# A change to a kernel

A Trainium2 kernel in raw Bass. Each change is traced through the code before it is run; then its result is given, and at the end why.

## The inputs

From the reference program:

~~~python
D_MODEL = 2048
BATCH = 1
SEQ = 256
DEPTH = 2
CHUNK = 64
Q_BLOCK = 128
N_A = DEPTH // 2
N_B = DEPTH - N_A
PLE_DIM = 256
RMS_EPS = 1e-6
NEG_INF = -1e30
SB_HEAD_DIM = 128
SB_HEADS = D_MODEL // SB_HEAD_DIM
SB_WIDTH = SB_HEADS * SB_HEAD_DIM
QK_NOPE_DIM = 128
QK_ROPE_DIM = 64
V_HEAD_DIM = 128
MLA_HEADS = D_MODEL // V_HEAD_DIM
Q_LORA_RANK = D_MODEL // 4
KV_LORA_RANK = D_MODEL // 4
MLA_WIDTH = MLA_HEADS * V_HEAD_DIM
QK_HEAD_DIM = QK_NOPE_DIM + QK_ROPE_DIM
ROPE_THETA = 10000.0
DEPTH_2 = 1
MIX_WIDTH = D_MODEL
ATTN_WIDTH = MIX_WIDTH // 2
CONV_WIDTH = MIX_WIDTH - ATTN_WIDTH
N_HEADS = 8
HEAD_DIM = ATTN_WIDTH // N_HEADS
QK_DIM = HEAD_DIM // 2
CONV_K = 3
D_FF = ((8 * D_MODEL + 3 * 256 - 1) // (3 * 256)) * 256
N_BUCKETS = 32
MAX_DISTANCE = 128
NORM_EPS = 1e-6
SUBLN_EPS = 1e-5
IN_COLS = 3 * ATTN_WIDTH + 3 * CONV_WIDTH
_drawn_inputs = setup_inputs
def setup_inputs(seed=0):
    out = dict(first_inputs(seed))
    for name, value in second_inputs(seed + 1).items():
        if name != "x":
            out[name + "_2"] = value
    return out
def setup_inputs(seed=0):
    import zlib
    import numpy as np
    out = dict(_drawn_inputs(seed))
    spreads = {}
    factors = {'lambda_q2_2': 8.0,
     'lambda_k2_2': 8.0,
     'subln_gain_2': 31.068,
     'conv_norm_gain_2': 22.538,
     'norm_ffn_post_2': 2.675,
     'lambda_q1_2': 64.0,
     'lambda_k1_2': 8.0}
    for name, (base, spread) in spreads.items():
        noise = np.random.default_rng([zlib.crc32(name.encode()), seed]).standard_normal(out[name].shape)
        drawn = base * np.exp(spread * noise) if base else spread * noise
        out[name] = __import__('jax').numpy.asarray(drawn.astype(out[name].dtype))
    for name, factor in factors.items():
        out[name] = (out[name] * factor).astype(out[name].dtype)
    return out
~~~

## The kernel

This version passes the check below. Parts that the changes do not touch are left out, as marked.

~~~python
import itertools
import math
from collections import deque
from contextlib import ExitStack
from dataclasses import dataclass, field
import numpy as np
import concourse.bass as bass
from concourse import mybir
F32 = mybir.dt.float32
F32R = mybir.dt.float32r
BF16 = mybir.dt.bfloat16
ALU = mybir.AluOpType
ACT = mybir.ActivationFunctionType
AX = mybir.AxisListType
P = 128
S = 256
D = 2048
KD = D // P
ROWS = [("pre0", 16), ("pre1", 16), ("mixpre", 16), ("post0", 16), ("post1", 16), ("kv", 16), ("mixpost", 16),
        ("ffnpre", 16), ("ffnpost", 16), ("ckv", 4), ("cq", 4), ("cw0", 8), ("cw1", 8), ("cw2", 8), ("cn", 8),
        ("sub", 1)]
GCOL = {n: sum(r for _, r in ROWS[:i]) for i, (n, r) in enumerate(ROWS)}
NROW2 = sum(r for _, r in ROWS) - P
NRAW = 3
NSPL = 4
AHEAD = 4
CH = 1024
CONST = ["ident", "flip", "tri", "ones", "perm", "mask", "cos", "sin", "negones"]
CW = {"cos": 256, "sin": 256}
NCST = sum(CW.get(n, P) for n in CONST)
OUTB = ((0, 4), (4, 4), (8, 4), (12, 2), (14, 2))
OUTB2 = ((0, 4), (4, 2), (6, 4), (10, 4), (14, 2))
RESB = ((0, 1), (1, 1)) + tuple((c, 2) for c in range(2, KD, 2))
YPARTS = ((0, 0, 1024), (0, 1024, 2048), (1, 0, 1024), (1, 1024, 1536), (1, 1536, 2048))
APART = (("mixpost", 7),)
XPARTS = ((0, 2), (2, 4), (4, 6), (6, 8), (8, 12), (12, 16))
QBLOCKS = ((0, P), (P, 384))
class Signals:
    def __init__(self):
        self.count, self.when, self.final = {}, {}, False
    def begin(self, final):
        self.count, self.final = {}, final
    def ev(self, sem, *names, by=1):
        n = self.count.get(sem, 0) + by
        self.count[sem] = n
        for name in names:
            self.when[name] = (sem, n)
        return sem, by
    def now(self, sem):
        return sem, self.count.get(sem, 0)
    def at(self, *name):
        return self.when[name] if self.final else None
class Waits:
    def __init__(self, e):
        self.e, self.seen = e, {}
    def wait_ge(self, *tokens):
        for token in tokens:
            if token is not None and self.seen.get(token[0], 0) < token[1]:
                self.seen[token[0]] = token[1]
                self.e.wait_ge(*token)
class Blank:
    def _none(self, *a, **kw):
        return self
# ... lines 64 to 97 left out
    def pairs(self):
        return (self.nt + 1) // 2
    def width(self, p):
        return min(2, self.nt - 2 * p)
class Plan:
    def __init__(self):
        self.steps, self.made = [], set()
        self.fg, self.bg = deque(), deque()
        self.groups, self.chunks = {}, []
        self.bank = {}
        self.ring = 0
        self.split = self.split_lo = 0
    def put(self, kind, *args, makes=()):
        self.steps.append((kind, *args))
        self.made.update(makes)
# ... lines 113 to 125 left out
    def drain(self, queue):
        while queue:
            self.turn(queue)
    def need(self, name):
        while name not in self.made:
            if not self.fg and not self.bg:
                raise ValueError(f"nothing makes {name}")
            self.turn(self.fg)
            if name not in self.made:
                self.turn(self.bg)
    def take(self, n):
        b = self.ring
        self.ring = (b + n) % 6
        return [(b + i) % 6 for i in range(n)]
    def splits(self, upto):
        while self.split <= min(upto, self.total - 1):
            self.put("split_hi", self.split)
            self.split += 1
        while self.split_lo <= min(upto - 1, self.total - 1):
            self.put("split_lo", self.split_lo)
            self.split_lo += 1
    def begin(self, g, banks=None):
        nb = 2 if g.natural else (g.nt + 1) // 2 * (1 if g.one else 2)
        g.banks = banks or self.take(nb)
        g.bank_war = {b: self.bank.get(b) for b in g.banks}
        if g.name in self.groups:
            raise ValueError(f"two groups named {g.name}")
        self.groups[g.name] = g
    def feed(self, g):
# ... lines 155 to 160 left out
        else:
            parts = [(0, len(ks) * w, g.src[ks[0] * P:(ks[-1] + 1) * P, g.c0:g.c0 + w]
                      .rearrange("(c p) n -> p c n", p=P))]
        i = len(self.chunks)
        self.chunks.append((parts, len(ks) * w))
        g.chunks.append(i)
        self.splits(i + AHEAD - 1)
        for k in ks:
            self.need((*g.x, k))
        self.put("chunk", i, g.name, ci, ks, 0)
        self.turn(self.bg)
        self.put("chunk", i, g.name, ci, ks, 1)
        self.turn(self.fg)
        self.turn(self.bg)
    def rest(self, g):
        while g.fed < len(g.kts):
            self.feed(g)
    def dense(self, g, banks=None):
        self.begin(g, banks)
        self.rest(g)
    def evict(self, g):
        kind = "nat" if g.natural else "tmp" if g.tmp else "evict"
        self.put(kind, g.name)
        for b in g.banks:
            self.bank[b] = ("free", g.name, 0 if g.natural else g.banks.index(b) // (1 if g.one else 2))
    def last_chunk(self):
        return ("used", len(self.chunks) - 1)
def build(nc, a, cst, onehot, gains, lams, out):
    ctx = ExitStack()
    with ctx:
        BASE = 16512
        pos = [BASE]
        def at_(name, shape, dt, off):
            return nc.alloc_sbuf_tensor_at(name, shape, dt, offset=off)
        def sb(name, shape, dt=F32):
            n = int(np.prod(shape[1:])) * (2 if dt == BF16 else 4)
            t = at_(name, shape, dt, pos[0])
            pos[0] += (n + 31) // 32 * 32
            return t
        xT = sb("xT", [P, KD, S])
        H = sb("H", [P, KD, 2 * S], F32R)
        R1 = pos[0]
        O = at_("O", [P, KD, 2 * S], F32R, R1)
        SL = [R1 + 32768 + 18432 * s for s in range(2)]
# ... lines 205 to 209 left out
        T = at_("T", [P, KD, S], F32, SL[0])
        PP = at_("PP", [P, KD, S], F32, SL[1])
        RAWL = {"ckv": at_("RAWL0", [P, 4, S], F32, SL[1]), "cq": at_("RAWL1", [P, 4, S], F32, SL[0])}
        GC = at_("GC", [P, 4, S], F32, SL[0] + 12288)
        CT = [at_(f"CT{m}", [P, 4, S], F32, SL[1 - m] + 12288 * (1 - m)) for m in range(2)]
        XNAT = at_("XNAT", [P, 2, D], F32, BASE + 16384)
        GROW = at_("GROW", [P, D], F32, BASE + 32768)
        ACTS = at_("ACTS", [P, 24, 2 * S], F32R, R1)
        T2 = at_("T2", [P, 2, D], F32, R1 + 49152)
        SG = at_("SG", [P, 4, S], F32, R1 + 65536)
        XN = at_("XN", [P, 2, D], F32, SL[0])
        GN = at_("GN", [P, 2, P], F32, SL[1])
        OH = at_("OH", [32, 384], F32, SL[1] + 1024)
        RB = at_("RB", [32, 8], F32, SL[1] + 2560)
        MR = at_("MR", [1, 384], F32, SL[1] + 2592)
        BV = at_("BV", [8, 384], F32, SL[1] + 4128)
        LM = at_("LM", [1, 4, 64], F32, SL[1] + 5664)
        LP = at_("LP", [1, 2, 64], F32, SL[1] + 6688)
        LS = at_("LS", [1, 8], F32, SL[1] + 7200)
        NG = at_("NG", [P, 2, P], F32, SL[1] + 7232)
        pos[0] = R1 + 69632
        L1 = pos[0]
        CKV = sb("CKV", [P, 4, 2 * S], F32R)
        CQ = sb("CQ", [P, 4, 2 * S], F32R)
        RT = at_("RT", [P, 8, S], F32, L1)
        KR = sb("KR", [P, S])
        PN = sb("PN", [P, 2, S])
        RAW = sb("RAW", [P, NRAW, CH])
        WH = sb("WH", [P, NSPL, CH], F32R)
        WL = sb("WL", [P, NSPL, CH], F32R)
        CS = sb("CS", [P, NCST])
# ... lines 241 to 246 left out
        GAIN = sb("GAIN", [P, 256])
        NLAM = sb("NLAM", [P, 3])
        EPS = sb("EPS", [P, 1])
        TMP = [sb(f"TMP{i}", [P, 2, S]) for i in range(2)]
        SQ = sb("SQ", [P, 2, S])
        ACC = sb("ACC", [P, 2, S])
        RSX = sb("RSX", [P, S])
        RS = sb("RS", [P, S])
        RC = sb("RC", [P, 2])
# ... lines 256 to 259 left out
        SUMS = sb("SUMS", [P, 2, P], F32R)
        RV, RW = SQ[:, 0, :], SQ[:, 1, :]
        SM = sb("SM", [P, 16])
        TMPG = [sb(f"TMPG{i}", [P, 2, S]) for i in range(2)]
        if pos[0] > 229344:
            raise ValueError(f"SBUF over by {pos[0] - 229344}")
        ps = ctx.enter_context(nc.psum_tensor("ps", [P, 8, 512], F32))
        bvd = nc.dram_tensor("bvd", (8, 384), F32, kind="Internal").ap()
        def sem(name):
            return ctx.enter_context(nc.semaphore(name))
        dense_done, turned, summed_sq, attended = sem("dense_done"), sem("turned"), sem("summed_sq"), sem("attended")
        hi_ready, copied, x_high, squared, act_att = (sem(n) for n in ("hi_ready", "copied", "x_high", "squared",
                                                                      "act_att"))
        lo_ready, evicted, x_low, added, dve_att, small = (sem(n) for n in ("lo_ready", "evicted", "x_low", "added",
                                                                            "dve_att", "small"))
# ... lines 275 to 277 left out
        landed = {n: sem(f"in_{n}") for n in in_names}
        out_done = sem("out_done")
        sig = Signals()
        ev, at, now = sig.ev, sig.at, sig.now
        def gain(name, c, n=1):
            return GAIN[:, GCOL[name] + c:GCOL[name] + c + n]
        def bc(ap, n=2):
            return ap.unsqueeze(1).broadcast_to([P, n, ap.shape[-1]])
        def backwards(ap):
            dims = [list(d) for d in ap.ap]
            step, n = dims[-1]
            return bass.AP(ap.tensor, ap.offset + step * (n - 1), dims[:-1] + [[-step, n]])
        def halves(ap):
            return ap.rearrange("p (b n) -> p b n", b=2)
        def goal(g, p):
            if g.tmp:
                return TMPG[g.tmp0 + p][:, :, :]
            dst = g.dst[:, 2 * p:2 * p + g.width(p), :]
            return backwards(dst) if g.back else dst
        def blocks_of(norm):
            return OUTB2 if norm == "mixpost" else OUTB
        def apart_block(norm):
            i = LASTSQ[norm]
            return next(f"out2_{n_}" for n_, (t0, _) in enumerate(blocks_of(norm)) if t0 == 2 * i)
        def tiles(t, c):
            return t[:, c:c + 2, :]
        LASTSQ = {"pre0": 7, "post0": 7, "kv": 7, "ckv": 1, "cq": 1, "post1": 7, "mixpre": 7, "conv": 3,
                  "mixpost": 7, "ffnpre": 7}
        NDIM = {"ckv": 512, "cq": 512, "conv": 1024}
        def ordered(total):
            pl = Plan()
            pl.total = total
            K16 = list(range(KD))
            def task(*units):
                return deque(u if isinstance(u, tuple) else (None, u) for u in units)
            def do(kind, *args, makes=(), frees=(), bank=()):
                def unit():
                    pl.put(kind, *args, *[pl.bank.get(b) for b in bank], makes=makes)
                    for b, name in frees:
                        pl.bank[b] = name
                return unit
            def both(*units):
                def unit():
                    for u in units:
                        u()
                return unit
            def xfetch(c):
                return do("xfetch", c, makes=[("xcopy", c)], bank=[4 + c // 2 % 2],
                          frees=[(4 + c // 2 % 2, ("xcopy", c))])
            def xgain(c):
                return do("xgain", c, makes=[("h0", c), ("h0", c + 1)])
            def square(norm, i):
                return do("square", norm, i, makes=[("sq", norm, i)])
            def addsq(norm, i):
                return do("addsq", norm, i)
            def rstd(norm, cols=False, b=6):
                units = [do("ones", norm, b, bank=[b], frees=[(b, ("rs", norm))]), do("rstd", norm, b,
                                                                                      makes=[("rs", norm)])]
                return units
            def rcols(norm):
                return do("rcols", norm, bank=[7], frees=[(7, ("rc", norm))], makes=[("rc", norm)])
            pl.put("idle", 2, "first")
            do("gain0", bank=[7], frees=[(7, ("gain0",))])()
            pl.put("idle", 3, "first")
            xfetch(0)()
            pl.put("idle", 2, "first")
            xfetch(2)()
            pl.put("idle", 4, "first")
            xgain(0)()
            pl.splits(1)
            xgain(2)()
            pl.bg.append(task(xfetch(4)))
            units = [both(xfetch(c + 2), xgain(c)) if c + 2 < KD else xgain(c) for c in range(4, KD, 2)]
            units += [square("pre0", 0)]
            units += [both(square("pre0", i), addsq("pre0", i)) for i in range(1, 7)]
            units += [both(square("pre0", 7), addsq("pre0", 7), do("mark", makes=[("sqx",)]))]
            pl.fg.append(task(*units))
            setup = [(("sqx",), None), None, both(*rstd("pre0")), None, None, None, rcols("pre0"),
                     do("gain1", bank=[7], frees=[(7, ("gain1",))]), do("consts"),
# ... lines 357 to 361 left out
            def att_a(p):
                h0 = 2 * p
                return task(
                    do("a_scores", p, bank=[6, 7]), do("a_exp", p), None, do("a_soft", p), do("a_split", p), None, None,
                    do("a_cum", p), None, None,
                    do("a_pv", p, makes=[("pv", "A", p)]),
                    (("g", "A", p // 2), do("gated", "A", p, frees=[(6, ("ogate", "A", p)), (7, ("ogate", "A", p))])),
                    do("gated_low", "A", p, makes=[("o0", h0), ("o0", h0 + 1)]))
            w = a["w_in_a"][0]
            h = ("h0",)
            def head(name, c0, dst, war, **kw):
                g = Group(name, w, c0, 4, K16, H, h, dst=dst, war=war, **kw)
                pl.dense(g)
                pl.evict(g)
# ... lines 376 to 426 left out
            def residual(norm, war, made):
                units = []
                for n_, (c, n) in enumerate(RESB):
                    u = [do("res", norm, c, n, war)]
                    if n_:
                        c0, n0 = RESB[n_ - 1]
                        u.append(do("res_low", norm, c0, n0, makes=[(*made, c0 + q) for q in range(n0)]))
                    units.append(both(*u))
                units.append(do("res_low", norm, KD - 2, 2, makes=[(*made, KD - 2), (*made, KD - 1)]))
                return units
# ... lines 437 to 441 left out
                def pp(m, banks=None):
                    g = Group(f"pp{l}_{m}", wpp, 512 * m, 4, [0, 1], CQ, ("ptile", l), dst=PP[:, 4 * m:4 * m + 4, :],
                              war=(("pv", "AB"[l], 7),), one=True)
                    pl.dense(g, banks)
                    return g
# ... lines 447 to 462 left out
                def gated(m):
                    pl.evict(gates[m])
                    pl.put("sigm", l, m)
                    made = [[(nextnorm, 4 * m + 2 * n_ + q) for q in range(2)] for n_ in range(2)]
                    war = pl.o_read if l else pl.h_read
                    pl.fg.append(task(do("gupd", l, m), do("next", l, m, 0, war, makes=made[0]),
                                      do("next", l, m, 1, war, makes=[*made[1], ("next", l, m, 1)])))
# ... lines 470 to 504 left out
            def kr_view(j, k):
                if j:
                    return []
                src = a["w_dkv"][k * P:(k + 8) * P, 512:576].rearrange("(a p) b -> p a b", p=P)
                return [(r0, None, src) for r0 in (0, 64)]
# ... lines 510 to 519 left out
            def att_b(p):
                h0 = 2 * p
                j = p // 2
                return task(
                    (("rope", j), do("b_scores", p, bank=[6, 7])), do("b_soft", p), None, do("b_prob", p), None,
                    do("b_turn", p), None, do("b_pv", p, makes=[("pv", "B", p)]),
                    (("g", "B", j), do("gated", "B", p, pl.hkv_read,
                                       frees=[(6, ("ogate", "B", p)), (7, ("ogate", "B", p))])),
                    do("gated_low", "B", p, makes=[("o1", h0), ("o1", h0 + 1)]))
# ... lines 529 to 534 left out
                def groupb(name, src, xs, x, dst, kts=K4, **kw):
                    g = Group(f"{name}b{j}", src, kw.pop("c0", 512 * j), kw.pop("nt", 4), kts, xs, x, dst=dst, **kw)
                    pl.dense(g)
                    pl.evict(g)
                def group_g():
                    groupb("g", a["w_in_b"][0], O, ("hb",), gT[s], kts=K16, c0=512 + 512 * j, norm="kv", silu=True,
                           war=war)
                    pl.made.add(("g", "B", j))
# ... lines 543 to 548 left out
                def vq(jj, k, j=j):
                    return [(jj * 512, 512, w_uq[k * P:(k + 1) * P, 4 * j:4 * j + 4, 0:128])]
                def vr(jj, k, j=j):
                    return [(jj * 256, 256, w_uq[k * P:(k + 1) * P, 4 * j:4 * j + 4, 128:192])]
# ... lines 553 to 567 left out
            def att_c(hd):
                return task(
                    do("c_scores", hd, bank=[6, 7]), do("c_bias", hd), do("c_soft", hd), None, do("c_prob", hd), None, None, None,
                    do("c_turn", hd), None,
                    do("c_pv", hd, makes=[("pv", "C", hd)], frees=[(6, ("ccopy", hd))]),
                    None, do("c_ones", hd), do("c_rstd", hd, frees=[(7, ("cvar", hd))]),
                    do("c_norm", hd, pl.xs_read), do("c_low", hd, makes=[("o2", hd)]))
            def block2(name, c0, **kw):
                g = Group(name, w, c0, 4, K16, H, h, norm="mixpre", **kw)
                pl.dense(g)
                pl.need(("rs", "mixpre"))
                return g
# ... lines 580 to 619 left out
            def up(f, f0):
                tiles_ = ("a24",) if f0 else ("a", 0)
                ups = [do("up", f, n_, f - f0, acts_war) for n_ in range(2)]
                low = [do("up_low", f, n_, f - f0, makes=[(*tiles_, 4 * f + 2 * n_ + q) for q in range(2)]
                          + ([("up", f, 1)] if n_ else [])) for n_ in range(2)]
                pl.fg.append(task(ups[0], both(ups[1], low[0]), low[1]))
# ... lines 626 to 685 left out
        INRSX = ("pre0", "kv", "mixpre", "ffnpre")
        XHIGH = {"post0": O, "post1": O, "mixpost": H}
        def normed(norm):
            return RSX if norm in INRSX else RS
        def sq_source(norm, i):
            if norm == "pre0":
                return tiles(xT, 2 * i), ("xcopy", 2 * i)
            if norm in ("post0", "post1", "mixpost"):
                out_ = {"post0": "out0_", "post1": "out1_", "mixpost": "out2_"}[norm]
                n_, t0 = next((n_, t0) for n_, (t0, nt) in enumerate(blocks_of(norm)) if t0 <= 2 * i < t0 + nt)
                return tiles(T, 2 * i), ("sum", f"{out_}{n_}", i - t0 // 2)
            if norm == "kv":
                return tiles(xT, 2 * i), ("xnew", 0, 2 * i)
            if norm == "mixpre":
                return tiles(xT, 2 * i), ("xnew", 1, 2 * i)
            if norm in ("ckv", "cq"):
                return tiles(RAWL[norm], 2 * i), ("ready", norm, i)
            if norm == "conv":
                return tiles(CT[i // 2], 2 * (i % 2)), ("cmix", i // 2, i % 2)
            return tiles(xT, 2 * i), ("xres", "mixpost", max(2 * i, 1))
        def slot_of(kind, p):
            return (p // 2) % 2, 2 * (p % 2)
        def rope_tiles(which):
            return [KR[:, :]] if which == "kr" else [qR[which % 2][:, i, :] for i in range(2)]
        def tensor_engine(e):
            pe = Waits(e)
            def mm(o, l, r, start=False):
                return e.matmul(o, l, r, start=start, stop=True, skip_group_check=True)
            def idle(n, when):
                l, r = (TMPG[1][:, 0, 0:P], TMPG[1][:, 1, 0:P]) if when == "first" else (C["ones"], C["cos"][:, 0:P])
                for _ in range(n):
                    mm(ps[:, 6 if when == "first" else 7, S:384], l, r, True)
            def tr(o, i):
                idn = C["ident"] if i.shape[0] == P else C["ident"][0:i.shape[0], 0:i.shape[0]]
                return e.transpose(o, i, idn)
# ... lines 721 to 774 left out
            def pv(kind, slot, vi, nb, p):
                for j in range(nb):
                    vc = (vi + j) * P
                    mm(ps[:, 6 + j, P:S], Vn[slot][:, 1, vc:vc + P], F1[:, j, S:384], True)
                    m = mm(ps[:, 6 + j, 0:S], Vn[slot][:, 0, vc:vc + P], F1[:, j, 0:S])
                m.then_inc(*ev(attended, ("pv", kind, p)))
            def turn(j):
                tr(ps[:, 6 + j, 0:P], F2[:, j, 0:P])
                tr(ps[:, 6 + j, P:S], F2[:, j, P:S])
                return tr(ps[:, 6 + j, S:384], F2[:, j, S:384])
            for kind, *args in steps:
                if kind == "chunk":
                    chunk(*args)
                elif kind == "ones_acc":
                    norm, b, war = args
                    pe.wait_ge(at(*war) if war else None, at("in", "cst"), at("acc", norm, LASTSQ[norm] - 1))
                    mm(ps[:, b, 0:S], C["ones"], ACC[:, 0, :], True)
                    mm(ps[:, b, 0:S], C["ones"], ACC[:, 1, :])
# ... lines 793 to 795 left out
                        pe.wait_ge(at("zeros",))
                    idle(n, when)
                elif kind == "gain0":
                    pe.wait_ge(at("in", "ident"), at("in", "gain0"))
                    tr(ps[:, 7, 0:P], GN[:, 0, :]).then_inc(*ev(turned, ("tgain0",)))
                elif kind == "xfetch":
                    c, war = args
                    b = 4 + c // 2 % 2
                    part = next(m for m, (c0, c1) in enumerate(XPARTS) if c0 <= c < c1)
                    pe.wait_ge(at("in", f"x{part}"), at(*war) if war else None)
                    for j in range(2):
                        for t in range(2):
                            m = tr(ps[:, b, j * S + t * P:j * S + (t + 1) * P], XN[:, t, (c + j) * P:(c + j + 1) * P])
                    m.then_inc(*ev(turned, ("xt", c)))
                elif kind == "ones":
                    norm, b, war = args
                    i = LASTSQ[norm]
                    apart = (norm, i) in APART
                    if not apart:
                        pe.wait_ge(at(*war) if war else None, at("in", "cst"), at("acc", norm, i))
                        pe.wait_ge(at("folded", norm))
                        mm(ps[:, b, 0:S], C["ones"], ACC[:, 0, :], True).then_inc(*ev(summed_sq, ("ones", norm)))
                    else:
                        pe.wait_ge(at("sqhalf", norm))
                        mm(ps[:, b, 0:S], C["ones"], SQ[:, 0, :])
                        pe.wait_ge(at("sq", norm, i))
                        mm(ps[:, b, 0:S], C["ones"], SQ[:, 1, :]).then_inc(*ev(summed_sq, ("ones", norm)))
                        idle(18, norm)
                elif kind == "rcols":
# ... lines 825 to 827 left out
                    tr(ps[:, 7, 0:P], rs[:, 0:P])
                    tr(ps[:, 7, P:S], rs[:, P:S]).then_inc(*ev(turned, ("trc", norm)))
                elif kind == "gain1":
                    pe.wait_ge(at(*args[0]), at("in", "gain1"))
                    tr(ps[:, 7, 0:NROW2], GN[0:NROW2, 1, :]).then_inc(*ev(turned, ("tgain1",)))
                elif kind == "biasrow":
                    pe.wait_ge(at(*args[0]), at("in", "oh"), at("in", "rb"), at("in", "mr"))
# ... lines 835 to 935 left out
        def scalar_engine(e):
            ac = Waits(e)
            table = [0]
            def act(o, i, f, **kw):
                need = 1 if f in (ACT.Exp, ACT.Ln) else 2 if f in (ACT.Silu, ACT.Sigmoid) else table[0]
                if need == 1 and table[0] != 1:
                    e.preload_act_table_set("natural_log_exp_and_others")
                table[0] = need
                return e.activation(o, i, f, **kw)
            def exp_table():
                if table[0] != 1:
                    e.preload_act_table_set("natural_log_exp_and_others")
                    table[0] = 1
            sq_free, acc_free = [None], [None]
            def softmax_exp(b0, n, scale, p, kind):
                for j in range(n):
                    for q, (c0, c1) in enumerate(QBLOCKS):
                        cc = 2 * q + j
                        m = e.activation(F2[:, j, c0:c1], ps[:, b0 + j, c0:c1], ACT.Exp, bias=SM[:, 4 + cc:5 + cc],
                                         scale=scale, accum_out=SM[:, 8 + cc:9 + cc])
                m.then_inc(*ev(act_att, ("exps", kind, p)))
            for kind, *args in steps:
# ... lines 958 to 962 left out
                elif kind in ("evict", "tmp"):
# ... lines 964 to 966 left out
                    for p in range(g.pairs):
# ... lines 968 to 972 left out
                        if g.one:
                            act(dst, ps[:, b, :].rearrange("p (a b) -> p a b", a=2), ACT.Copy).then_inc(
                                *ev(copied, ("free", g.name, p), ("ready", g.name, p)))
                            continue
                        act(dst, ps[:, b:b + n, S:2 * S], ACT.Copy).then_inc(*ev(copied, ("half", g.name, p)))
                    if g.silu:
                        for p in range(g.pairs):
# ... lines 980 to 987 left out
                        ac.wait_ge(at("rc", g.norm))
                        act(g.dst[:, 0, :], ps[:, b, :], ACT.Copy, scale=RC[:, 0:1])
                        m = act(g.dst[:, 1, :], ps[:, b + 1, :], ACT.Copy, scale=RC[:, 1:2])
                    else:
                        m = act(g.dst[:, :, :], ps[:, b:b + 2, :], ACT.Copy)
                    m.then_inc(*ev(copied, ("free", g.name, 0), ("ready", g.name, 0)))
                elif kind == "xfetch" and args[0] >= 4:
                    c = args[0]
                    ac.wait_ge(at("xt", c))
                    act(tiles(xT, c), ps[:, 4 + c // 2 % 2, :].rearrange("p (j s) -> p j s", j=2), ACT.Copy).then_inc(
                        *ev(x_high, ("xcopy", c)))
                elif kind == "xgain":
                    c, = args
                    ac.wait_ge(at("xcopy", c), at("gain0",))
                    act(H[:, c, 0:S], xT[:, c, :], ACT.Copy, scale=gain("pre0", c))
                    act(H[:, c + 1, 0:S], xT[:, c + 1, :], ACT.Copy, scale=gain("pre0", c + 1)).then_inc(
                        *ev(x_high, ("xhi", "h0", c)))
                elif kind == "square" and (args[0], args[1]) in APART:
                    norm, i = args
                    g = groups[apart_block(norm)]
                    ac.wait_ge(at("full", g.name, 0), at(*sq_free[0]))
                    act(SQ[:, 0, :], ps[:, g.banks[0], 0:S], ACT.Square).then_inc(*ev(squared, ("sqhalf", norm)))
                    ac.wait_ge(at("full", g.name, 1))
                    act(SQ[:, 1, :], ps[:, g.banks[1], 0:S], ACT.Square).then_inc(*ev(squared, ("sq", norm, i)))
                elif kind == "square":
                    norm, i = args
                    src, ready = sq_source(norm, i)
                    dst = SQ if i else ACC
                    ac.wait_ge(at(*ready), at(*sq_free[0]) if i and sq_free[0] else None,
                               at(*acc_free[0]) if not i and acc_free[0] else None)
                    act(dst[:, :, :], src, ACT.Square).then_inc(
# ... lines 1019 to 1021 left out
                elif kind == "rstd":
                    norm, b = args
                    rs = normed(norm)
                    exp_table()
                    ac.wait_ge(at("ones", norm), at("eps",))
                    act(RW, ps[:, b, 0:S], ACT.Ln, scale=1.0 / NDIM.get(norm, D), bias=EPS[:, :]).then_inc(
                        *ev(squared, ("ln", norm)))
# ... lines 1029 to 1061 left out
                elif kind == "gated":
                    which, p = args[0], args[1]
                    OB = {"A": O, "B": H}[which]
# ... lines 1065 to 1194 left out
        def scalar_loads(e):
            e.dma_start(GN[:, 0, :], gains[0:P, :]).then_inc(*ev(landed["gain0"], ("in", "gain0"), by=16))
        def vector_engine(e):
            dv = Waits(e)
            def tt(o, x, y, op):
                return e.tensor_tensor(o, x, y, op)
            def stt(o, x, s, y, op0, op1):
                return e.scalar_tensor_tensor(out=o, in0=x, scalar=s, in1=y, op0=op0, op1=op1)
            def ts(o, x, s1, op0, s2=None, op1=None):
                if op1 is None:
                    return e.tensor_scalar(o, x, s1, None, op0)
                return e.tensor_scalar(o, x, s1, s2, op0, op1)
            def newton(o, v, w, done):
                stt(w, o, -0.5, o, ALU.mult, ALU.mult).then_inc(*ev(small))
                dv.wait_ge(now(small))
                tt(w, w, v, ALU.mult).then_inc(*ev(small))
                dv.wait_ge(now(small))
                stt(o, w, 1.5, o, ALU.add, ALU.mult).then_inc(*ev(small, done))
            def low_of(dst, c, name, n, *events):
                for j in range(n):
                    m = stt(dst[:, c + j, S:2 * S], xT[:, c + j, :], gain(name, c + j),
                            dst[:, c + j, 0:S].bitcast(F32), ALU.mult, ALU.subtract)
                m.then_inc(*ev(x_low, *events))
            def sum_squares(norm, i):
                tt(ACC[:, :, :], ACC[:, :, :], SQ[:, :, :], ALU.add).then_inc(*ev(added, ("acc", norm, i)))
                if i == LASTSQ[norm] and (norm, i) not in APART:
                    dv.wait_ge(now(added))
                    tt(ACC[:, 0, :], ACC[:, 0, :], ACC[:, 1, :], ALU.add).then_inc(*ev(added, ("folded", norm)))
            def softmax_max(b0, n, scale, p, kind):
                dv.wait_ge(now(dve_att))
                e.tensor_reduce(SM[:, 0:n], ps[:, b0:b0 + n, 0:P], AX.X, ALU.max)
                e.tensor_reduce(SM[:, 2:2 + n], ps[:, b0:b0 + n, P:384], AX.X, ALU.max).then_inc(*ev(dve_att))
                dv.wait_ge(now(dve_att))
                ts(SM[:, 4:8], SM[:, 0:4], -scale, ALU.mult).then_inc(*ev(dve_att, ("negmax", kind, p)))
            def softmax_sum(p, kind):
                dv.wait_ge(at("exps", kind, p))
                e.reciprocal(SM[:, 12:16], SM[:, 8:12]).then_inc(*ev(dve_att))
                dv.wait_ge(now(dve_att))
            e.memset(TMPG[1][:, :, :], 0.0).then_inc(*ev(small, ("zeros",)))
            e.memset(EPS[:, :], 1e-6).then_inc(*ev(small, ("eps",)))
            for kind, *args in steps:
# ... lines 1236 to 1241 left out
                elif kind in ("evict", "tmp"):
# ... lines 1243 to 1255 left out
                    if g.norm:
                        dv.wait_ge(at("rs", g.norm))
                        for p, dst in enumerate(dsts):
                            dv.wait_ge(at("sum", g.name, p))
                            stt(dst, dst, g.scale, bc(RSX[:, :]), ALU.mult, ALU.mult).then_inc(
                                *ev(evicted, ("scaled", g.name, p), *([] if g.silu else [("ready", g.name, p)])))
                    elif g.scale != 1.0:
                        pass
                elif kind == "late_scale":
                    g, norm, silu = groups[args[0]], args[1], args[2]
                    dv.wait_ge(at("rs", norm))
                    for p in range(g.pairs):
                        dst = TMPG[g.tmp0 + p][:, :, :] if g.tmp else g.dst[:, 2 * p:2 * p + 2, :]
                        dv.wait_ge(at("sum", g.name, p))
                        stt(dst, dst, g.scale, bc(RSX[:, :]), ALU.mult, ALU.mult).then_inc(
                            *ev(evicted, ("scaled", g.name, p), *([] if silu else [("ready", g.name, p)])))
                elif kind == "gain0":
                    dv.wait_ge(at("tgain0",))
                    e.tensor_copy(GAIN[:, 0:P], ps[:, 7, 0:P]).then_inc(*ev(small, ("gain0",)))
                elif kind == "xfetch":
                    c = args[0]
                    b = 4 + c // 2 % 2
                    if c < 4:
                        dv.wait_ge(at("xt", c))
                        e.tensor_copy(tiles(xT, c), ps[:, b, :].rearrange("p (j s) -> p j s", j=2)).then_inc(
                            *ev(x_low, ("xcopy", c)))
                elif kind == "xgain":
                    c, = args
                    dv.wait_ge(at("xhi", "h0", c), at("gain0",), at("xcopy", c))
                    low_of(H, c, "pre0", 2, ("h0", c), ("h0", c + 1))
                elif kind == "addsq":
                    norm, i = args
                    dv.wait_ge(at("sq", norm, i), at("acc", norm, i - 1))
                    sum_squares(norm, i)
                elif kind == "rstd":
                    norm, b = args
# ... lines 1292 to 1301 left out
                elif kind == "gain1":
                    dv.wait_ge(at("tgain1",))
                    e.tensor_copy(GAIN[:, P:P + NROW2], ps[:, 7, 0:NROW2]).then_inc(*ev(small, ("gain1",)))
                    dv.wait_ge(now(small))
                    ts(gain("sub", 0), gain("sub", 0), 0.8, ALU.mult).then_inc(*ev(small, ("subgain",)))
                elif kind == "consts":
                    dv.wait_ge(at("in", "ident"), at("in", "neg"), at("in", "cst"))
                    e.tensor_copy(identb[:, :], C["ident"])
                    e.tensor_copy(negb[0][:, :], NG[:, 0, :])
                    e.tensor_copy(SUMS[:, 0, :], C["tri"])
                    e.tensor_copy(SUMS[:, 1, :], C["negones"])
# ... lines 1313 to 1368 left out
                elif kind == "gated_low":
                    which, p = args
                    OB = {"A": O, "B": H}[which]
# ... lines 1372 to 1587 left out
                elif kind == "finish":
                    dv.wait_ge(at("rs", "ffnpost"), at("rowed", 3), at("dgain", 3, 1))
                    for n_, (t_, c0, c1) in enumerate(YPARTS):
                        d = T2[:, t_, c0:c1]
                        stt(d, d, RC[:, t_:t_ + 1], XNAT[:, t_, c0:c1], ALU.mult, ALU.add).then_inc(
                            *ev(added, ("y", n_)))
        def sync_engine(e):
            sp = Waits(e)
            xr = a["x"].rearrange("a (t p) d -> p (a t) d", p=P)
            def load_chunk(i):
                slot = i % NRAW
                if i >= NRAW:
                    sp.wait_ge(at("lo", i - NRAW))
                for off, n, src in chunks[i][0]:
                    dst = RAW[:, slot, off:off + n] if n else RAW[:, slot, :].rearrange(
                        "p (a b) -> p a b", b=P)[:, :, off:off + 64]
                    if n and len(src.shape) == 3:
                        dst = dst.rearrange("p (a b) -> p a b", a=src.shape[1])
                    e.dma_start(dst, src).then_inc(*ev(raw_in[slot], ("raw", i), by=16))
            e.dma_start(CS[:, 0:P], cst[:, 0:P]).then_inc(*ev(landed["ident"], ("in", "ident"), by=16))
            def load_x(m):
                c0, c1 = XPARTS[m]
                e.dma_start(XN[:, :, P * c0:P * c1], xr[:, :, P * c0:P * c1]).then_inc(
                    *ev(landed[f"x{m}"], ("in", f"x{m}"), by=16))
            for m in range(NRAW):
                load_x(m)
                load_chunk(m)
            for kind, *args in steps:
                if kind == "split_lo":
                    if args[0] + NRAW < len(chunks):
                        load_chunk(args[0] + NRAW)
                    if NRAW + args[0] < len(XPARTS):
                        load_x(NRAW + args[0])
                elif kind == "pload":
                    sp.wait_ge(at("tp", 0))
                    e.dma_start(PN[:, :, :], a["p"][1, 0].rearrange("(t p) d -> p t d", p=P)).then_inc(
                        *ev(landed["p1"], ("in", "p1"), by=16))
            y = out.rearrange("a (t p) d -> p (a t) d", p=P)
            for n_, (t_, c0, c1) in enumerate(YPARTS):
                sp.wait_ge(at("y", n_))
                e.dma_start(y[:, t_, c0:c1], T2[:, t_, c0:c1]).then_inc(*ev(out_done, ("out",), by=16))
            sp.wait_ge(at("in", "bv"), at("out",))
        def gpsimd_engine(e):
            gp = Waits(e)
            gp.wait_ge(at("in", "x5"))
            e.dma_start(CS[:, P:NCST], cst[:, P:NCST]).then_inc(*ev(landed["cst"], ("in", "cst"), by=16))
            e.dma_start(NG[:, :, :], cst[:, NCST:NCST + 2 * P].rearrange("p (a b) -> p a b", a=2)).then_inc(
                *ev(landed["neg"], ("in", "neg"), by=16))
            e.dma_start(PN[:, :, :], a["p"][0, 0].rearrange("(t p) d -> p t d", p=P)).then_inc(
                *ev(landed["p0"], ("in", "p0"), by=16))
            e.dma_start(GN[0:NROW2, 1, :], gains[P:P + NROW2, :]).then_inc(
                *ev(landed["gain1"], ("in", "gain1"), by=16))
            e.dma_start(OH[:, :], onehot[0:32, :]).then_inc(*ev(landed["oh"], ("in", "oh"), by=16))
            e.dma_start(MR[:, :], onehot[32:33, :]).then_inc(*ev(landed["mr"], ("in", "mr"), by=16))
            e.dma_start(RB[:, :], a["rel_bias_2"]).then_inc(*ev(landed["rb"], ("in", "rb"), by=16))
            e.dma_start(LM[:, :, :], lams).then_inc(*ev(landed["lm"], ("in", "lm"), by=16))
            gp.wait_ge(at("biasrow",))
            e.dma_start(bvd, BV[:, :]).then_inc(*ev(landed["bv"], ("in", "bv"), by=16))
            war = next(args[0] for kind, *args in steps if kind == "rtload")
            gp.wait_ge(at("in", "bv"), at("ptile", 1, 1), at(*war))
            for h_ in range(8):
                src = bass.AP(bvd.tensor, h_ * 384, [[1, P], [1, S]])
                e.dma_start(RT[:, h_, :], src).then_inc(*ev(landed["rt"], ("in", "rt"), by=16))
            gp.wait_ge(at("used", plan.h3_read))
            e.dma_start(GROW[:, :], bass.AP(gains.tensor, GCOL["ffnpost"] * P, [[0, P], [1, D]])).then_inc(
                *ev(landed["grow"], ("in", "grow"), by=16))
# ... lines 1654 to 1659 left out
        def _(e):
            tensor_engine(e)
        @block.vector
        def _(e):
            vector_engine(e)
        @block.scalar
        def _(e):
            scalar_loads(e)
            scalar_engine(e)
        @block.gpsimd
        def _(e):
            gpsimd_engine(e)
        @block.sync
        def _(e):
            sync_engine(e)
_INS = ["x", "p", "w_in_a", "w_out_a", "w_in_b", "w_uq", "w_out_b", "w_dkv", "w_uk", "w_uv", "w_ple_proj",
        "w_ple_gate", "w_in_2", "w_out_2", "rel_bias_2", "w_gate_2", "w_up_2", "w_down_2"]
def constants():
    f = np.float32
    i = np.arange(P)
    t = {}
    t["ident"] = np.eye(P, dtype=f)
    t["flip"] = np.eye(P, dtype=f)[::-1]
    t["tri"] = -(i[:, None] >= i[None, :]).astype(f)
    t["ones"] = np.ones((P, P), f)
    perm = np.zeros((P, P), f)
    perm[i ^ 32, i] = 1.0
    t["perm"] = perm
    t["mask"] = (i[:, None] < i[None, :]).astype(f)
# ... lines 1689 to 1695 left out
    cst = np.concatenate([t[n].astype(f) for n in CONST + ["negA", "negB"]], axis=1)
# ... lines 1697 to 1706 left out
def kernel(**inputs):
# ... lines 1708 to 1711 left out
    for name in _INS:
        v = np.ascontiguousarray(inputs[name])
        arrays[f"in_{name}"] = v
        aps[name] = nc.dram_tensor(f"in_{name}", v.shape, mybir.dt.from_np(v.dtype), kind="ExternalInput").ap()
    cst, oh = constants()
    arrays["cst"], arrays["oh"] = cst, oh
    c_ap = nc.dram_tensor("cst", cst.shape, F32, kind="ExternalInput").ap()
    o_ap = nc.dram_tensor("oh", oh.shape, F32, kind="ExternalInput").ap()
# ... lines 1720 to 1725 left out
    g_ap = nc.dram_tensor("gains", arrays["gains"].shape, F32, kind="ExternalInput").ap()
    l_ap = nc.dram_tensor("lams", arrays["lams"].shape, F32, kind="ExternalInput").ap()
    y = nc.dram_tensor("out", (1, S, D), F32, kind="ExternalOutput").ap()
# ... lines 1729 to 1732 left out
~~~

## The check

Each version is built for the chip and then run in the instruction-level simulator with its race detector on. The run must end, and the outputs must be finite and agree with the reference within bounds. A version can fail by a data race, a semaphore race, a deadlock, NaN or inf, wrong values, a read of memory that it has not written, or a refusal by the build. The simulator fills memory that was never written with NaN and refuses most reads of bytes that still belong to an earlier tile. The race detector takes semaphore waits and drains, with what follows from them, as order. Queue order serves between TensorE's matmuls and transposes, except in the row-tile case below; on another engine it does not order a compute instruction's write after an earlier compute instruction's read, whatever the distance. It also counts as data races, when nothing orders them, two engines on one PSUM bank and 32-partition quadrant, reads included; two matmuls from different row tiles of one tiling mode into one bank and quadrant; and two Pool instructions in which different Q7 cores both read or both write the same 16 partitions, the cores being counted from each operand's start partition. A wait on an engine's compute instruction covers its earlier compute instructions. Most reads of SBUF or PSUM bytes last written under another tensor's name are refused, padding included.

## Change 1, to the kernel above

~~~diff
--- before.py
+++ after.py
@@ -24,8 +24,9 @@
 NRAW = 3
 NSPL = 4
 AHEAD = 4
+NEAR = 8
 CH = 1024
-CONST = ["ident", "flip", "tri", "ones", "perm", "mask", "cos", "sin", "negones"]
+CONST = ["ident", "tri", "ones", "perm", "mask", "cos", "sin", "negones"]
 CW = {"cos": 256, "sin": 256}
 NCST = sum(CW.get(n, P) for n in CONST)
 OUTB = ((0, 4), (4, 4), (8, 4), (12, 2), (14, 2))
@@ -34,6 +35,7 @@
 YPARTS = ((0, 0, 1024), (0, 1024, 2048), (1, 0, 1024), (1, 1024, 1536), (1, 1536, 2048))
 APART = (("mixpost", 7),)
 XPARTS = ((0, 2), (2, 4), (4, 6), (6, 8), (8, 12), (12, 16))
+FIRST = (("x", 0), ("w", 0), ("x", 1), ("w", 1), ("w", 2), ("x", 2), ("x", 3))
 QBLOCKS = ((0, P), (P, 384))
 class Signals:
     def __init__(self):
@@ -137,11 +139,11 @@
         b = self.ring
         self.ring = (b + n) % 6
         return [(b + i) % 6 for i in range(n)]
-    def splits(self, upto):
+    def splits(self, upto, lag=1):
         while self.split <= min(upto, self.total - 1):
             self.put("split_hi", self.split)
             self.split += 1
-        while self.split_lo <= min(upto - 1, self.total - 1):
+        while self.split_lo <= min(upto - lag, self.total - 1):
             self.put("split_lo", self.split_lo)
             self.split_lo += 1
     def begin(self, g, banks=None):
@@ -164,7 +166,10 @@
         i = len(self.chunks)
         self.chunks.append((parts, len(ks) * w))
         g.chunks.append(i)
-        self.splits(i + AHEAD - 1)
+        if i < NEAR:
+            self.splits(i + 1, 0)
+        else:
+            self.splits(i + min(AHEAD - 1, 2 + (i - NEAR) // 2))
         for k in ks:
             self.need((*g.x, k))
         self.put("chunk", i, g.name, ci, ks, 0)
@@ -322,10 +327,10 @@
                         u()
                 return unit
             def xfetch(c):
-                return do("xfetch", c, makes=[("xcopy", c)], bank=[4 + c // 2 % 2],
-                          frees=[(4 + c // 2 % 2, ("xcopy", c))])
-            def xgain(c):
-                return do("xgain", c, makes=[("h0", c), ("h0", c + 1)])
+                return do("xfetch", c, bank=[4 + c // 2 % 2],
+                          frees=[(4 + c // 2 % 2, ("xcopy", c + 1))])
+            def xgain(c, n=2):
+                return do("xgain", c, n, makes=[("h0", c + j) for j in range(n)])
             def square(norm, i):
                 return do("square", norm, i, makes=[("sq", norm, i)])
             def addsq(norm, i):
@@ -341,13 +346,12 @@
             pl.put("idle", 3, "first")
             xfetch(0)()
             pl.put("idle", 2, "first")
+            xgain(0, 1)()
+            pl.splits(0, 0)
+            xgain(1, 1)()
             xfetch(2)()
-            pl.put("idle", 4, "first")
-            xgain(0)()
-            pl.splits(1)
-            xgain(2)()
-            pl.bg.append(task(xfetch(4)))
-            units = [both(xfetch(c + 2), xgain(c)) if c + 2 < KD else xgain(c) for c in range(4, KD, 2)]
+            pl.put("idle", 1, "first")
+            units = [xgain(2)] + [both(xfetch(c), xgain(c)) for c in range(4, KD, 2)]
             units += [square("pre0", 0)]
             units += [both(square("pre0", i), addsq("pre0", i)) for i in range(1, 7)]
             units += [both(square("pre0", 7), addsq("pre0", 7), do("mark", makes=[("sqx",)]))]
@@ -689,7 +693,7 @@
             return RSX if norm in INRSX else RS
         def sq_source(norm, i):
             if norm == "pre0":
-                return tiles(xT, 2 * i), ("xcopy", 2 * i)
+                return tiles(xT, 2 * i), ("xcopy", 2 * i + 1)
             if norm in ("post0", "post1", "mixpost"):
                 out_ = {"post0": "out0_", "post1": "out1_", "mixpost": "out2_"}[norm]
                 n_, t0 = next((n_, t0) for n_, (t0, nt) in enumerate(blocks_of(norm)) if t0 <= 2 * i < t0 + nt)
@@ -806,7 +810,8 @@
                     for j in range(2):
                         for t in range(2):
                             m = tr(ps[:, b, j * S + t * P:j * S + (t + 1) * P], XN[:, t, (c + j) * P:(c + j + 1) * P])
-                    m.then_inc(*ev(turned, ("xt", c)))
+                        if j or not c:
+                            m.then_inc(*ev(turned, ("xt", c + j)))
                 elif kind == "ones":
                     norm, b, war = args
                     i = LASTSQ[norm]
@@ -991,17 +996,17 @@
                     else:
                         m = act(g.dst[:, :, :], ps[:, b:b + 2, :], ACT.Copy)
                     m.then_inc(*ev(copied, ("free", g.name, 0), ("ready", g.name, 0)))
-                elif kind == "xfetch" and args[0] >= 4:
+                elif kind == "xfetch" and args[0]:
                     c = args[0]
-                    ac.wait_ge(at("xt", c))
+                    ac.wait_ge(at("xt", c + 1))
                     act(tiles(xT, c), ps[:, 4 + c // 2 % 2, :].rearrange("p (j s) -> p j s", j=2), ACT.Copy).then_inc(
-                        *ev(x_high, ("xcopy", c)))
+                        *ev(x_high, ("xcopy", c), ("xcopy", c + 1)))
                 elif kind == "xgain":
-                    c, = args
-                    ac.wait_ge(at("xcopy", c), at("gain0",))
-                    act(H[:, c, 0:S], xT[:, c, :], ACT.Copy, scale=gain("pre0", c))
-                    act(H[:, c + 1, 0:S], xT[:, c + 1, :], ACT.Copy, scale=gain("pre0", c + 1)).then_inc(
-                        *ev(x_high, ("xhi", "h0", c)))
+                    c, n = args
+                    ac.wait_ge(at("xcopy", c + n - 1), at("gain0",))
+                    for k in range(c, c + n):
+                        m = act(H[:, k, 0:S], xT[:, k, :], ACT.Copy, scale=gain("pre0", k))
+                    m.then_inc(*ev(x_high, ("xhi", "h0", c)))
                 elif kind == "square" and (args[0], args[1]) in APART:
                     norm, i = args
                     g = groups[apart_block(norm)]
@@ -1275,14 +1280,13 @@
                 elif kind == "xfetch":
                     c = args[0]
                     b = 4 + c // 2 % 2
-                    if c < 4:
-                        dv.wait_ge(at("xt", c))
-                        e.tensor_copy(tiles(xT, c), ps[:, b, :].rearrange("p (j s) -> p j s", j=2)).then_inc(
-                            *ev(x_low, ("xcopy", c)))
+                    for j in () if c else range(2):
+                        dv.wait_ge(at("xt", j))
+                        e.tensor_copy(xT[:, j, :], ps[:, b, j * S:(j + 1) * S]).then_inc(*ev(x_low, ("xcopy", j)))
                 elif kind == "xgain":
-                    c, = args
-                    dv.wait_ge(at("xhi", "h0", c), at("gain0",), at("xcopy", c))
-                    low_of(H, c, "pre0", 2, ("h0", c), ("h0", c + 1))
+                    c, n = args
+                    dv.wait_ge(at("xhi", "h0", c), at("gain0",), at("xcopy", c + n - 1))
+                    low_of(H, c, "pre0", n, *[("h0", c + j) for j in range(n)])
                 elif kind == "addsq":
                     norm, i = args
                     dv.wait_ge(at("sq", norm, i), at("acc", norm, i - 1))
@@ -1609,15 +1613,14 @@
                 c0, c1 = XPARTS[m]
                 e.dma_start(XN[:, :, P * c0:P * c1], xr[:, :, P * c0:P * c1]).then_inc(
                     *ev(landed[f"x{m}"], ("in", f"x{m}"), by=16))
-            for m in range(NRAW):
-                load_x(m)
-                load_chunk(m)
+            for what, m in FIRST:
+                (load_x if what == "x" else load_chunk)(m)
             for kind, *args in steps:
                 if kind == "split_lo":
                     if args[0] + NRAW < len(chunks):
                         load_chunk(args[0] + NRAW)
-                    if NRAW + args[0] < len(XPARTS):
-                        load_x(NRAW + args[0])
+                    if args[0] in (1, 2):
+                        load_x(3 + args[0])
                 elif kind == "pload":
                     sp.wait_ge(at("tp", 0))
                     e.dma_start(PN[:, :, :], a["p"][1, 0].rearrange("(t p) d -> p t d", p=P)).then_inc(
@@ -1629,10 +1632,13 @@
             sp.wait_ge(at("in", "bv"), at("out",))
         def gpsimd_engine(e):
             gp = Waits(e)
-            gp.wait_ge(at("in", "x5"))
-            e.dma_start(CS[:, P:NCST], cst[:, P:NCST]).then_inc(*ev(landed["cst"], ("in", "cst"), by=16))
+            for n_, c0 in enumerate(range(P, NCST, 2 * P)):
+                gp.wait_ge(at("lo", 8 + n_))
+                e.dma_start(CS[:, c0:min(c0 + 2 * P, NCST)], cst[:, c0:min(c0 + 2 * P, NCST)]).then_inc(
+                    *ev(landed["cst"], ("in", "cst"), by=16))
             e.dma_start(NG[:, :, :], cst[:, NCST:NCST + 2 * P].rearrange("p (a b) -> p a b", a=2)).then_inc(
                 *ev(landed["neg"], ("in", "neg"), by=16))
+            gp.wait_ge(at("lo", 14))
             e.dma_start(PN[:, :, :], a["p"][0, 0].rearrange("(t p) d -> p t d", p=P)).then_inc(
                 *ev(landed["p0"], ("in", "p0"), by=16))
             e.dma_start(GN[0:NROW2, 1, :], gains[P:P + NROW2, :]).then_inc(
@@ -1679,7 +1685,6 @@
     i = np.arange(P)
     t = {}
     t["ident"] = np.eye(P, dtype=f)
-    t["flip"] = np.eye(P, dtype=f)[::-1]
     t["tri"] = -(i[:, None] >= i[None, :]).astype(f)
     t["ones"] = np.ones((P, P), f)
     perm = np.zeros((P, P), f)
~~~

### Trace

1. The hunks, in order.
 - Constants: `NEAR = 8` is new; "flip" leaves CONST, so CS and `cst` narrow.
 - `FIRST` sets the first x and weight loads.
 - `splits(upto, lag=1)`: the lag of split_lo becomes a parameter.
 - `feed`: chunks 0 to 7 call `splits(i + 1, 0)`; later ones have a growing lookahead. WH, WL and RAW slots are touched.
 - Planner `xfetch`/`xgain`: no "xcopy" in made, frees name `("xcopy", c + 1)`, and xgain takes n. Banks 4 and 5.
 - Opening: xgain(0,1), splits(0,0), xgain(1,1), xfetch(2), idle 1, then the fg units.
 - `sq_source`: pre0 waits on the odd xcopy.
 - PE xfetch: for c = 0, one increment of `turned` per j.
 - ACT xfetch now serves c >= 2; ACT xgain loops over n.
 - DVE xfetch: only c = 0, in two copies; DVE xgain over n.
 - Sync: FIRST, then x4 and x5 after split_lo 1 and 2.
 - Pool: cst in several DMAs behind `lo` tokens; p0 and gain1 behind lo 14.
 - `constants`: no flip.

2. Width of CS. Without flip there are six names of 128 columns (ident, tri, ones, perm, mask, negones) and two of 256, so NCST = 768 + 512 = 1280. CS shrinks by 512 bytes per partition, so space is safe. `cst` is built from the same CONST list, and NG reads columns 1280 to 1536 of it, where negA and negB lie. Whether an unprinted line still uses `C["flip"]` cannot be seen; the deciding lines are left out.

3. Pool cst DMAs. `range(128, 1280, 256)` gives 128, 384, 640, 896, 1152: five pieces, the last ending at 1280. Each adds 16 to `landed["cst"]`, and `ev` overwrites `("in", "cst")`, leaving the token at 80. Can a consumer pass on a partial count? The only printed token for this semaphore is 80, which needs all five full increments. The Trainium skill's warning about DMAs in flight sharing one semaphore concerns intermediate waits; none is printed. Closed by `self.when[name] = (sem, n)`.

4. Can those Pool waits close a cycle? The pieces wait for lo 8 to lo 12, gain1 for lo 14. The first consumers of these are PE `ones` pre0, PE `gain1` and DVE `consts`, all in the setup task behind `("sqx",)`. The fg units are xgain(2), six fetch/gain pairs, square 0, six square/addsq pairs, and the last: 15 units. One fg turn per fed chunk puts xgain(2) at chunk 0, xgain(14) at chunk 6, square 0 at chunk 7 and sqx at chunk 14. At chunk 12, `splits(12 + min(3, 4))` is splits(15), which emits split_lo 14. So lo 14 stands before setup in every engine's step order, and the split slots it needs belong to chunk 10, already issued. The body of `turn` is left out, but with this order no cycle shows.

5. Does each chunk find its tiles? With 512 columns and CH 1024, a chunk takes at most two k, so chunk i needs none past k = 2i+1. Chunk 0 needs h0 0 and at most 1, made by xgain(0,1) and xgain(1,1). Chunk 1 needs none past 3, and 2 and 3 are made in chunk 0's fg turn. Chunk 7 needs none past 15, and 14 and 15 are made after chunk 6. `need` covers any shortfall.

6. Splits. Opening: splits(0,0) emits hi 0 and lo 0. Chunk 0: hi 1, lo 1. Chunk 7: hi 8, lo 8. Chunk 8: splits(10) gives hi 9, hi 10, lo 9. Lookahead never exceeds three chunks, so with NSPL = 4 the slot of chunk i+3 was last used by chunk i-1, already issued. No cycle.

7. Sync loads. FIRST loads x0, w0, x1, w1, w2, x2, x3. split_lo 0 brings w3 (waits lo 0), split_lo 1 brings w4 and x4, split_lo 2 brings w5 and x5. xfetch(8) comes at chunk 3 and xfetch(12) at chunk 5, while split_lo 1 and 2 are planned at chunks 0 and 1. Each x part has its own semaphore and its own columns of XN. All six parts are loaded once. Closed.

8. PE xfetch for c = 0. The bank is b = 4 + 0 = 4. The code is
 `m = tr(ps[:, b, j * S + t * P:j * S + (t + 1) * P], ...)`
 then `if j or not c: m.then_inc(*ev(turned, ("xt", c + j)))`.
 j = 0 writes columns 0 to 255 of bank 4 and its second transpose raises `turned` for xt 0. j = 1 goes straight on to columns 256 to 511 of bank 4, with no wait between, and raises xt 1. A row of ps is 512 fp32 values, 2 KiB, one bank, so both halves share it, on all 128 partitions.

9. The reader: `for j in () if c else range(2): dv.wait_ge(at("xt", j))`, then `e.tensor_copy(xT[:, j, :], ps[:, b, j * S:(j + 1) * S])`. The first copy starts once xt 0 is raised and reads bank 4, columns 0 to 255. Is it ordered against PE's two j = 1 transposes? PE waits on nothing from DVE between the halves, and DVE does not wait for xt 1 until its second copy. So the VectorE read of bank 4 and the TensorE writes of bank 4 are unordered, in every quadrant. Disjoint columns do not help: the Trainium skill's PSUM page says two engines on one bank and quadrant collide even at disjoint columns, and asks for a guard by bank. The check counts this as a data race. The earlier text waited for the one increment after all four transposes, which had closed the pair.

10. Could some earlier wait hide it? DVE before this copy has the memsets and the gain0 copy, which waits for tgain0, earlier on PE than xfetch(0). None covers a j = 1 transpose. The suspicion stands, and follows from program order alone.

11. Other fetches. For c >= 2 the only increment is at j = 1, and ACT waits `at("xt", c + 1)`, so the whole bank is written before ACT reads. For reuse, xfetch(4) takes war `("xcopy", 1)` on bank 4, the second DVE copy, which covers the first. xfetch(6) on bank 5 waits xcopy 3, raised by ACT's copy of tiles 2 and 3. The opening idles write bank 6. These close.

12. xgain. For (0,1) ACT waits xcopy 0 and gain0 and writes H tile 0; DVE waits xhi h0 0 and writes the low half. For (1,1) the names are xhi h0 1 and h0 1. For (2,2) the waits use xcopy 3, which shares its token with xcopy 2. Squares pre0 wait `2 * i + 1`: i = 0 gives xcopy 1, covering both DVE copies. Ordered.

13. Pool targets. CS, PN, the GN[:, 1] half and NG occupy bytes apart from XN, which spans 16384 bytes of SL[0]'s 18432. Dropping the x5 wait leaves no printed overlap. Closed.

14. Weighing. One fault is firm: TensorE's transposes of x tile 1 and VectorE's copy of x tile 0 meet in bank 4 with nothing between them. It lies near the start, before any chunk, and needs no special schedule. The hidden uses of flip are only unseen. The forecast is a data race of the PSUM bank kind.

Verdict before the run: it fails with a data race (chance of passing: 4 in 100).

### Result

The version failed with a data race.

~~~text
PsumBankConflict: PSUM bank conflict (core 0): DVE READ(ps) and the earlier PE WRITE(ps) both use PSUM bank 4, partitions 0-31, and nothing orders them: the earlier instruction is PE instruction #10 and engine DVE is only synchronized with PE instructions through #8.
Prior Instruction I-130 :  PE Matmult out=[dt.float32@ps_set+2432:[[4096, 128], [1, 128]]] in=[dt.float32@CS_92_set:[[1280, 128], [1, 128]], dt.float32@XN_74_set+2176:[[4096, 128], [1, 128]]] start_tensor_calc=True stop_tensor_calc=True is_transpose=True tile_size=(128, 128) tile_position=(0, 0)  update:S[turned]++1
Current Instruction I-13138 : DVE TensorCopy wait:S[turned]>=2 out=[dt.float32@xT_49_set:[[4096, 128], [1, 256]]] in=[dt.float32@ps_set+2048:[[4096, 128], [1, 256]]]  update:S[x_low]++1
~~~

## Trying a fix

Steps 8 and 9 found it: PE #10 (I-130, column 384 of bank 4) is tile 1's second transpose, and DVE's I-13138 waits only for `turned` 2. Separate banks keep the early copy; bank 3 serves, since its first chunk follows both copies.

~~~diff
--- before.py
+++ after.py
@@ -329,5 +329,5 @@
             def xfetch(c):
                 return do("xfetch", c, bank=[4 + c // 2 % 2],
-                          frees=[(4 + c // 2 % 2, ("xcopy", c + 1))])
+                          frees=[(4 + c // 2 % 2, ("xcopy", c + 1))] + ([] if c else [(3, ("xcopy", 1))]))
             def xgain(c, n=2):
                 return do("xgain", c, n, makes=[("h0", c + j) for j in range(n)])
@@ -810,5 +810,6 @@
                     for j in range(2):
                         for t in range(2):
-                            m = tr(ps[:, b, j * S + t * P:j * S + (t + 1) * P], XN[:, t, (c + j) * P:(c + j + 1) * P])
+                            m = tr(ps[:, b if c else b - j, j * S + t * P:j * S + (t + 1) * P],
+                                   XN[:, t, (c + j) * P:(c + j + 1) * P])
                         if j or not c:
                             m.then_inc(*ev(turned, ("xt", c + j)))
@@ -1283,5 +1284,5 @@
                     for j in () if c else range(2):
                         dv.wait_ge(at("xt", j))
-                        e.tensor_copy(xT[:, j, :], ps[:, b, j * S:(j + 1) * S]).then_inc(*ev(x_low, ("xcopy", j)))
+                        e.tensor_copy(xT[:, j, :], ps[:, b - j, j * S:(j + 1) * S]).then_inc(*ev(x_low, ("xcopy", j)))
                 elif kind == "xgain":
                     c, n = args
~~~

Tile 0 stays in bank 4 and tile 1 goes to bank 3, so the first copy meets no TensorE write. `xfetch(4)` still waits for xcopy 1; the first group on bank 3 inherits that token and needs h0 tiles made after it. The left-out chunk code likely handles this token as it does those of banks 4 and 5. A later fault, hidden by the early stop, in the split order or the constant loads remains the main risk. Chance of passing: 85 in 100.

The patched version passed the check.

The run confirms that the fault is cured: the early copy of tile 0 stays, and tile 1 gets a bank of its own (not run on a chip). It gives up bank 3 during the opening and no part of the change; no other printed fetch needs the same mend. The left-out chunk code's handling of the token, a guess in the forecast, was not tested alone.

## Why change 1 failed

The deciding rule is stated by the check and the Trainium skill's PSUM page alike: two engines may not access one bank and quadrant at once, even at different columns. Before the change, a single increment after all four transposes protected the pair. By that page a chip is exposed too, with PSUM_COLLISION and wrong read data when the accesses overlap (not run).

The trace in hindsight. The forecast was right. Steps 8 and 9 decided it, and step 10 rightly excluded an earlier covering wait. Steps 4 and 5 leaned on `turn`, whose body is left out, and on `feed`, partly left out, and step 2 left the use of "flip" open. The patched version keeps the constants, the cst pieces, the loads and the splits of change 1 as they were, and it passed, so none of those doubts was a fault under this check. A recount agrees with NCST 1280, the cst token of 80, the fifteen fg units and split_lo 14 at chunk 12.

To carry over. When one completion increment on a PSUM tile is split so that a reader on another engine can start on the first part, check that the remaining writes go to another bank or quadrant or are ordered against that read by a wait, since disjoint columns of one bank do not separate two engines.
